# A change to a kernel

A Trainium2 kernel in Tile. Each change is traced through the code before it is run; then its result is given, and at the end why.

## The inputs

From the reference program:

~~~python
D_MODEL = 1024
BATCH = 1
SEQ = 512
DEPTH = 1
SB_HEADS = 8
SB_HEAD_DIM = 64
SB_WIDTH = SB_HEADS * SB_HEAD_DIM
MLA_HEADS = 8
MLA_NOPE_DIM = 64
MLA_ROPE_DIM = 32
MLA_V_DIM = 64
MLA_Q_RANK = 384
MLA_KV_RANK = 256
MLA_QK_DIM = MLA_NOPE_DIM + MLA_ROPE_DIM
MLA_WIDTH = MLA_HEADS * MLA_V_DIM
ROPE_THETA = 10000.0
Q_BLOCK = 128
N_GROUPS = 4
EXPERTS_PER_GROUP = 8
N_EXPERTS = N_GROUPS * EXPERTS_PER_GROUP
TOP_K_IN_GROUP = 2
D_EXPERT = 256
DEEPNORM_ALPHA = (2.0 * DEPTH) ** 0.25
DEEPNORM_BETA = (8.0 * DEPTH) ** -0.25
LN_EPS = 1e-5
RMS_EPS = 1e-6
IN_SPLITS = (SB_WIDTH, SB_WIDTH, SB_WIDTH, MLA_Q_RANK, MLA_KV_RANK, MLA_ROPE_DIM, D_MODEL, D_MODEL)
IN_COLS = sum(IN_SPLITS)
N_MOD = 6
kernel_name = "hybrid_sb_mla_hmoe_deepnorm_adaln"
~~~

## The kernel

This version passes the check below. Parts that the changes do not touch are left out, as marked.

~~~python
import math
from collections import deque
from contextlib import ExitStack
import concourse.bass as bass
import concourse.tile as tile
from concourse import mybir
from concourse.bass import ds
from concourse.bass_types import dram_disjoint_views
from concourse.masks import make_identity
from concourse._compat import with_exitstack
F32 = mybir.dt.float32
F32R = mybir.dt.float32r
BF16 = mybir.dt.bfloat16
I32 = mybir.dt.int32
# ... lines 15 to 17 left out
AX = mybir.AxisListType
PSUM = bass.MemoryType.PSUM
DRAM = bass.MemoryType.DRAM
P = 128
D = 1024
S = 512
NT = S // P
KD = D // P
H = 8
HP = H // 2
NE = 32
DE = 256
CAP = 64
NSLOT = 2 * S
NPAD = NSLOT + 64
NF, NTL = 6, 3
YO = 14 * 192 + 2 * 128 + 8 * 96 + 8 * 64
NOVR = 640
NY = YO + NOVR
# ... lines 37 to 40 left out
ALPHA = 2.0 ** 0.25
# ... lines 42 to 50 left out
def tile_layer(ctx: ExitStack, tc: tile.TileContext, x, c, positions, w_ada, b_ada, w_in, mla_q_norm_g, w_q_up,
# ... lines 52 to 55 left out
    PE, ACT, DVE, POOL, SP = nc.tensor, nc.scalar, nc.vector, nc.gpsimd, nc.sync
    def gran(tag, shape, dtype=F32, name=None):
        return mp.tile([P] + shape, dtype, name=name or tag, tag=tag, bufs=1)
# ... lines 59 to 65 left out
    def tmp(tag, shape, dtype=F32, name=None):
        return mp.tile([P] + shape, dtype, name=name or tag, tag=tag, bufs=2)
# ... lines 68 to 70 left out
    cp = ctx.enter_context(tc.tile_pool(name="cp", bufs=1))
    mp = ctx.enter_context(tc.tile_pool(name="mp", bufs=1))
    dr = ctx.enter_context(tc.tile_pool(name="dr", bufs=1, space=DRAM))
# ... lines 74 to 76 left out
    ident = cp.tile([P, P], F32, name="ident")
# ... lines 78 to 92 left out
    POOL.affine_select(triu, triu, [[1, P]], ALU.is_gt, 0.0, base=0, channel_multiplier=-1)
    onesb = cp.tile([P, P], BF16, name="onesb")
    POOL.memset(onesb, 1.0)
    onesf = cp.tile([P, P], F32, name="onesf")
# ... lines 97 to 106 left out
        u.row = row_
        row_ += P * u.ntl
    units = [pairs[0], pairs[1], pairs[2], quads[0], pairs[3], quads[1], pairs[4], pairs[5], pairs[6], pairs[7], quads[2], quads[3]]
    Ys = dr.tile([2 * S, D], F32, name="Ys")
    Yv = dr.tile([NOVR, D], F32, name="Yv")
    zero = [(y, lo) for y, n in ((Ys, 2 * S), (Yv, NOVR)) for lo in range(0, n, P)]
    def zero_fill(n):
        for y, lo in zero[:n]:
# ... lines 115 to 129 left out
    ps = tc.tile_pool(name="ps", bufs=1, space=PSUM)
    ps_ = ps.__enter__()
    def pt(tag, bufs, name):
        return ps_.tile([P, 512], F32, tag=tag, bufs=bufs, name=name)
# ... lines 134 to 164 left out
    rtx = cp.tile([P, 1280], F32, name="rtx")
# ... lines 166 to 198 left out
        ACT.activation(part(uh, j), px, AF.Identity, bias=sh1c[:, j:j + 1], scale=s1c[:, j:j + 1])
# ... lines 200 to 204 left out
        lo = tmp("wlo", [768], F32R, "w1l")
# ... lines 206 to 215 left out
    class Queue:
# ... lines 217 to 220 left out
        def ahead(self, i, ns=2):
            for n in range(i, min(i + 1 + ns, len(self.items))):
                it = self.items[n]
# ... lines 224 to 226 left out
            for n in range(i, min(i + ns, len(self.items))):
                it = self.items[n]
# ... lines 229 to 427 left out
    def split_kr():
        raw = raws["kr"]
        ext = raw[:, :, P:256]
        for lo, a, n in ((0, 0, 32), (32, 0, 32), (64, 0, 32), (96, 16, 16), (112, 0, 16)):
# ... lines 432 to 443 left out
    for i, key, off, lo, n in ((3, "d3", 0, C_KVD, 256), (4, "d3", P, C_KVD, 256), (0, "d0", 0, C_QD, 256), (1, "d0", P, C_QD, 256), (2, "d2", 0, C_QD + 256, P)):
# ... lines 445 to 453 left out
    with tc.manual_schedule(engines={mybir.EngineType.Activation}):
        fq.until("k3")
        ACT.activation(rtab, ang, AF.Sin, scale=rc[:, 2:3])
# ... lines 457 to 502 left out
    def attention(score, v, oh, ol, npull, lag, before=None):
# ... lines 504 to 523 left out
    def weights_sb(z, W):
        be = tmp("be", [512], F32, "be")
        al = tmp("al", [512], F32, "al")
# ... lines 527 to 649 left out
    def score_mla(h, i):
# ... lines 651 to 654 left out
        st = mp.tile([P, 4], F32, name="st", tag="st", bufs=4)
# ... lines 656 to 677 left out
    gate1, gate2 = gate[:, 0, :], gate[:, 1, :]
# ... lines 679 to 691 left out
    wg = rt2[:, 320:640].rearrange("p (k n) -> p k n", n=40)
# ... lines 693 to 722 left out
    xhd = dr.tile([S, D], F32, name="xhd")
    xnd = dr.tile([S // 2, D], F32, name="xnd")
# ... lines 725 to 746 left out
    stats = {}
    for t in range(NT):
        stats[t] = cp.tile([P, 2, 6], F32, name=f"stats{t}")
# ... lines 750 to 756 left out
        hi, lo = wo[nh, k // 4]
        mh, ml = mixh[:, k, t * P:(t + 1) * P], mixl[t // 2][:, k, (t % 2) * P:(t % 2 + 1) * P]
        for n, (u_, w_) in enumerate(((mh, hi), (ml, hi), (mh, lo))):
# ... lines 760 to 762 left out
    etags = ["B2", "B3", "G3", "G0", "G1", "W0", "raw", "raw", "R4", "R5", "W1", "B0", "Q1", "G2", "B1"]
    NG = len(etags)
    egran = {}
# ... lines 766 to 772 left out
    def gran_tile(i):
        sl = i % NG
        if sl not in egran:
# ... lines 776 to 778 left out
    def load_gran(i, eng=None):
# ... lines 780 to 782 left out
        sl = i % NG
        gran_tile(i)
        kw = {}
        if eng is not None:
            if ("n", e) not in gval:
                gval["n", e] = SP.value_load(cni[0:1, e:e + 1], min_val=0, max_val=S)
            kw = dict(cond=gval["n", e] > 0)
        if e < NF:
            wsel = lambda w_, k: w_[0, e].rearrange("(p k) f -> p k f", k=k)
        else:
            if ("e", e) not in gval:
                gval["e", e] = SP.value_load(eid[0:1, e:e + 1], min_val=0, max_val=NE - 1)
            er = gval["e", e]
            wsel = lambda w_, k: w_[0][ds(er, 1)].rearrange("a (p k) f -> (a p) k f", k=k)
        if q < 2:
            t = egran[sl].rearrange("p (s k f) -> p s k f", s=2, k=4)
            for s_, w_ in enumerate((w_exp_gate, w_exp_up)):
                SP.dma_start(t[:, s_], wsel(w_, KD)[:, 4 * q:4 * q + 4, :], **kw)
        else:
            t = egran[sl].rearrange("p (k d) -> p k d", k=2)
            SP.dma_start(t, wsel(w_exp_down, 2), **kw)
        ew[e, q] = t
    for nh, kh in ((0, 0), (0, 1), (1, 0), (1, 1)):
        fq.add("wo", load_wo(nh, kh), lambda: 0, lambda w: iter(()))
    fq.until("ymla")
    for nh, kh in ((0, 0), (0, 1)):
        load_wo(nh, kh)() if ("wo", nh, kh) not in raws else None
        split_wo(nh, kh)
    a4 = [pt(t, 2, f"o{n}") for n, t in enumerate(("z", "z", "t", "t"))]
# ... lines 812 to 814 left out
    for k in range(KD):
        if k == 4:
            split_wo(1, 0)
            lng1 = gran("W1", [2, D], F32, "lng1")
# ... lines 819 to 821 left out
            for n, v in enumerate((ln1_g, ln1_b)):
                SP.dma_start(lng1[:, n], v[0].partition_broadcast(P))
            ACT.activation(lng1, lng1, AF.Copy, scale=ALPHA)
# ... lines 825 to 833 left out
    for lo, us in ((0, pairs), (16, quads[0:3]), (28, quads[3:4])):
        POOL.iota(rtab_s[:, lo:lo + len(us) * us[0].nb], [[384, len(us)], [us[0].r, us[0].nb]], base=us[0].row, channel_multiplier=0,
                  allow_small_or_imprecise_dtypes=True)
    iot = cp.tile([P, P], F32, name="iot")
    POOL.iota(iot, [[1, P]], base=0, channel_multiplier=0, allow_small_or_imprecise_dtypes=True)
    pcol = cp.tile([P, 1], F32, name="pcol")
    POOL.iota(pcol, [[0, 1]], base=0, channel_multiplier=1, allow_small_or_imprecise_dtypes=True)
    kc = cp.tile([P, 36], F32, name="kc")
    for o, v in ((kc[:, 0:32], iot[:, 0:32]), (kc[:, 32:33], pcol)):
        POOL.tensor_scalar(o, v, -32768.0, float(NF) * 32768.0, ALU.mult, ALU.add)
        POOL.tensor_scalar(o, o, 0.0, None, ALU.max)
        POOL.tensor_tensor(o, o, v, ALU.subtract)
    POOL.tensor_copy(kc[:, 33:34], pcol)
    pcol1 = kc[:, 32:33]
    tcon = cp.tile([P, 8], F32, name="tcon")
    for t in range(NT):
        POOL.memset(tcon[:, 2 * t:2 * t + 2], float(P * t))
    mv = cp.tile([P, NT, 4], F32, name="mv")
# ... lines 852 to 860 left out
    def norm1(t):
        r = xr[t // 2][:, t % 2, :]
        m = mv[:, t, :]
        DVE.bn_aggr(m[:, 0:2], stats[t])
        ACT.activation(m[:, 2:3], m[:, 1:2], AF.Sqrt, bias=epsr[:, 1:2])
        DVE.reciprocal(m[:, 2:3], m[:, 2:3])
        DVE.scalar_tensor_tensor(m[:, 3:4], m[:, 0:1], -1.0, m[:, 2:3], ALU.mult, ALU.mult)
        DVE.scalar_tensor_tensor(c2, cs0, m[:, 3:4], cs1, ALU.mult, ALU.add)
    def norm1_out(t):
        r = xr[t // 2][:, t % 2, :]
        m = mv[:, t, :]
        v = tmp("wlo", [D], F32, "xh")
        ACT.activation(v.rearrange("p (k q) -> p k q", k=KD), r.rearrange("p (q k) -> p k q", k=KD), AF.Identity,
                       bias=m[:, 3:4], scale=m[:, 2:3])
        POOL.dma_start(xhd[t * P:(t + 1) * P, :], v)
        if t < 2:
            ACT.activation(r, r, AF.Identity, bias=m[:, 3:4], scale=m[:, 2:3])
    def norm1_affine(t):
        r = xr[t // 2][:, t % 2, :]
        for n, op in ((0, ALU.mult), (1, ALU.add)):
            DVE.tensor_tensor(r, r, lng1[:, n], op)
        POOL.dma_start(xnd[t * P:(t + 1) * P, :], r)
    def affine_t(dst, src, tag, name):
        for hh in range(2):
            px = pt(tag, 2, name)
            for k in range(4):
                PE.transpose(px[:, k * P:(k + 1) * P], src[:, (hh * 4 + k) * P:(hh * 4 + k + 1) * P], ident)
            for k in range(4):
                kk = hh * 4 + k
                if hh:
                    ACT.activation(dst(kk), px[:, k * P:(k + 1) * P], AF.Identity, bias=vc[:, 1, kk:kk + 1], scale=vc[:, 0, kk:kk + 1])
                else:
                    DVE.tensor_scalar(dst(kk), px[:, k * P:(k + 1) * P], vc[:, 0, kk:kk + 1], vc[:, 1, kk:kk + 1], ALU.mult, ALU.add)
    vTs, pls = {}, {}
    def route_half(t, hh):
        r = xr[t // 2][:, t % 2, :]
        if hh == 0:
            vTs[t] = tmp("whi", [KD, P], F32, "vT")
            pls[t] = pt("t", 2, "pl")
        px = pt("z", 2, "pu")
        for k in range(4):
            PE.transpose(px[:, k * P:(k + 1) * P], r[:, (hh * 4 + k) * P:(hh * 4 + k + 1) * P], ident)
        pv = px.rearrange("p (k n) -> p k n", k=4)
        DVE.tensor_copy(vTs[t][:, 4 * hh:4 * hh + 2, :], pv[:, 0:2])
        ACT.copy(vTs[t][:, 4 * hh + 2:4 * hh + 4, :], pv[:, 2:4])
        for k in range(4 * hh, 4 * hh + 4):
            PE.matmul(pls[t][:, 0:40], vTs[t][:, k, :], wg[:, k, :], start=(k == 0), stop=(k == KD - 1))
    def route(t):
        L = Lg[:, t, :]
        DVE.scalar_tensor_tensor(L, pls[t][:, 0:40], mv[:, t, 2:3], c2, ALU.mult, ALU.add)
# ... lines 911 to 913 left out
        DVE.tensor_scalar(ixf[:, t, 0:4], iot[:, 0:4], ixf[:, t, 0:1], NEG, ALU.not_equal, ALU.mult)
        el = L[:, 8:40].rearrange("p (g e) -> p g e", g=4)
        DVE.tensor_tensor(el, el, ixf[:, t, 0:4].unsqueeze(2).to_broadcast([P, 4, 8]), ALU.add)
# ... lines 917 to 919 left out
        for j in range(2):
            DVE.tensor_scalar(A[:, t, j, :], iot[:, 0:32], ixf[:, t, j:j + 1], None, ALU.is_equal)
# ... lines 922 to 925 left out
    ah = {t: pt("fil", 2, "oh") for t in range(2)}
# ... lines 927 to 929 left out
    for t in range(NT):
        a = ah[t] if t < 2 else pt("fil", 2, "oh")
# ... lines 932 to 950 left out
    with tc.manual_schedule(engines={mybir.EngineType.Pool}):
        norm1_out(NT - 1)
        POOL.memset(gran_tile(13)[0:1, 0:1], 0.0)
    def count(*ts):
        for t in ts:
# ... lines 956 to 963 left out
    with tc.manual_schedule(engines={mybir.EngineType.DVE}):
# ... lines 965 to 967 left out
        DVE.tensor_tensor(cnt[:, 1, :], cnt[:, 1, :], cnt[:, 0, :], ALU.subtract)
        DVE.tensor_scalar(cnt[:, 1, 2:32], cnt[:, 1, 2:32], cnt[:, 0, 1:2], None, ALU.subtract)
        rk = cp.tile([P, NT, 32], F32, name="rk")
        DVE.tensor_tensor(rk, prk[:, 0:128].rearrange("p (t e) -> p t e", t=NT), cnt[:, 1, :].unsqueeze(1).to_broadcast([P, NT, 32]), ALU.add)
        DVE.tensor_scalar(rk[:, :, 1], prk[:, 0:128].rearrange("p (t e) -> p t e", t=NT)[:, :, 1], -1.0, float(NSLOT - 1), ALU.mult, ALU.add)
        posf = cp.tile([P, NT, 2], F32, name="posf")
        pm_ = ring("w")[:, 0:2 * P].rearrange("p (t j e) -> p t j e", t=NT, j=2)
        DVE.tensor_tensor(pm_, A, rk.unsqueeze(2).to_broadcast([P, NT, 2, 32]), ALU.mult)
        DVE.reduce_sum(posf, pm_, axis=AX.X)
# ... lines 977 to 980 left out
        DVE.tensor_scalar(hlf[:, 0, :], hlf[:, 0, :], MAGIC, None, ALU.subtract)
        DVE.scalar_tensor_tensor(hlf[:, 1, :], hlf[:, 0, :], -float(P), pf8, ALU.mult, ALU.add)
        lo1 = tmp("al", [8, P], BF16, "lo1")
        DVE.tensor_tensor(lo1, iot.unsqueeze(1).to_broadcast([P, 8, P]), hlf[:, 1, :].unsqueeze(2).to_broadcast([P, 8, P]), ALU.is_equal)
        hi1 = cp.tile([P, 8, 3, 8], BF16, name="hi1")
        DVE.tensor_tensor(hi1[:, :, 0, :], iot[:, 0:8].unsqueeze(1).to_broadcast([P, 8, 8]), hlf[:, 0, :].unsqueeze(2).to_broadcast([P, 8, 8]), ALU.is_equal)
        DVE.tensor_scalar(hi1[:, :, 1, :], hi1[:, :, 0, :], pcol, None, ALU.mult)
        DVE.tensor_tensor(hi1[:, :, 2, :], hi1[:, :, 0, :], tcon.unsqueeze(2).to_broadcast([P, 8, 8]), ALU.mult)
# ... lines 989 to 992 left out
        gidx = cp.tile([P, 8], I32, name="gidx")
        gidx_at = DVE.tensor_tensor(gidx, gif[:, 0, :], gif[:, 1, :], ALU.add).ins
    fl = cp.tile([1, 16], I32, name="fl")
    posy = cp.tile([P, NT, 2], F32, name="posy")
    row0 = identb.bitcast(F32)[:, 0:32]
    yo = onesf.rearrange("p (a e) -> p a e", a=4)
    ks = ring("sc")
    k32 = ks[0:32].rearrange("p (a e) -> p a e", e=32)
    row = lambda ap, n: ap.unsqueeze(1).to_broadcast([32, n, 32])
    col = lambda ap, n: ap.unsqueeze(2).to_broadcast([32, n, 32])
    i32 = ident[0:32, 0:32]
    cols = kc[0:32]
    with tc.issue_after(gidx_at), tc.manual_schedule(engines={mybir.EngineType.DVE}):
        DVE.scalar_tensor_tensor(ks[:, 0:32], cnt[:, 0, :], 32.0, kc[:, 0:32], ALU.mult, ALU.add)
        DVE.tensor_tensor(k32[:, 1:3], cnt[0:32], row(i32, 2), ALU.mult)
        DVE.reduce_sum(cols[:, 34:36], k32[:, 1:3], axis=AX.X)
        DVE.tensor_scalar(cols[:, 32:33], cols[:, 34:35], 32.0, cols[:, 32:33], ALU.mult, ALU.add)
        DVE.tensor_scalar(k32[:, 3], k32[:, 0], cols[:, 32:33], None, ALU.is_gt)
        DVE.reduce_sum(cols[:, 0:1], k32[:, 3], axis=AX.X)
        DVE.tensor_scalar(k32[:, 4], iot[0:32, 0:32], cols[:, 0:1], None, ALU.is_equal)
        DVE.tensor_tensor(k32[:, 5:8], row(k32[:, 4], 3), col(cols[:, 33:36], 3), ALU.mult)
        PE.matmul(prk[:, 256:352], onesf[0:32], k32[:, 5:8], start=True, stop=True)
        DVE.tensor_tensor(k32[:, 8], k32[:, 4], rtab_s, ALU.mult)
        DVE.reduce_sum(cols[:, 1:2], k32[:, 8], axis=AX.X)
        DVE.tensor_tensor(k32[:, 8], i32, cols[:, 1:2].to_broadcast([32, 32]), ALU.mult)
        PE.matmul(prk[:, 352:384], onesf[0:32], k32[:, 8], start=True, stop=True)
        by_slot = prk[:, 256:352].rearrange("p (a e) -> p a e", a=3)
        DVE.tensor_copy(cni, by_slot[:, 1])
        DVE.tensor_reduce(fl[:, 0:8], cni[0:1, 0:16].rearrange("p (u b) -> p u b", b=2), AX.X, ALU.max)
        DVE.tensor_reduce(fl[:, 8:12], cni[0:1, 16:32].rearrange("p (u b) -> p u b", b=4), AX.X, ALU.max)
        DVE.tensor_copy(eid, by_slot[:, 0])
        for t in range(NTL):
            for lo, hi, r in ((0, 16, 64), (16, 32, 32)):
                DVE.tensor_scalar(sti[:, t, lo:hi], by_slot[:, 2, lo:hi], float(r * t), float(NSLOT), ALU.add, ALU.min)
        DVE.tensor_copy(row0, prk[:, 352:384])
    def y_rows():
        y2 = gate1[:, 0:512].rearrange("p (a t e) -> p a t e", a=4, t=NT)
        DVE.tensor_scalar(pcol1, pcol, 1.0, None, ALU.add)
        bc = lambda ap: ap.unsqueeze(1).to_broadcast([P, NT, 32])
        rk3, sel_, pm_ = y2[:, 0], y2[:, 1], y2[:, 2:4]
        DVE.tensor_scalar(yo[:, 0, :], cnt[:, 0, :], float(-CAP * NTL), 0.0, ALU.add, ALU.max)
        DVE.tensor_tensor_scan(yo[:, 1, :], yo[:, 0, :], yo[:, 0, :], 0.0, ALU.add, ALU.bypass)
        DVE.tensor_tensor(yo[:, 1, :], yo[:, 1, :], yo[:, 0, :], ALU.subtract)
        DVE.tensor_scalar(yo[:, 1, :], yo[:, 1, :], float(YO - CAP * NTL), None, ALU.add)
        DVE.tensor_scalar(yo[:, 3, :], row0, float(quads[0].row), None, ALU.is_ge)
        DVE.tensor_scalar(yo[:, 2, :], yo[:, 3, :], -32.0, 64.0, ALU.mult, ALU.add)
        DVE.tensor_scalar(yo[:, 3, :], yo[:, 3, :], 32.0, 64.0, ALU.mult, ALU.add)
        DVE.tensor_tensor(rk3, rk, bc(cnt[:, 1, :]), ALU.subtract)
        DVE.tensor_scalar(rk3[:, :, 1], rk[:, :, 1], -1.0, float(NSLOT - 1), ALU.mult, ALU.add)
        DVE.tensor_tensor(sel_, rk3, bc(yo[:, 2, :]), ALU.is_ge)
        DVE.tensor_tensor(pm_[:, 0], rk3, bc(yo[:, 2, :]), ALU.subtract)
        DVE.tensor_tensor(pm_[:, 0], pm_[:, 0], bc(yo[:, 2, :]), ALU.is_ge)
        DVE.tensor_tensor(pm_[:, 0], pm_[:, 0], sel_, ALU.add)
        DVE.tensor_tensor(pm_[:, 0], pm_[:, 0], bc(yo[:, 3, :]), ALU.mult)
        DVE.tensor_tensor(yo[:, 3, :], row0, yo[:, 1, :], ALU.subtract)
        DVE.tensor_tensor(pm_[:, 0], pm_[:, 0], bc(yo[:, 3, :]), ALU.add)
        DVE.tensor_scalar(sel_, rk3, float(CAP * NTL), None, ALU.is_lt)
        DVE.tensor_tensor(sel_, sel_, pm_[:, 0], ALU.mult)
        DVE.tensor_tensor(rk3, rk3, bc(yo[:, 1, :]), ALU.add)
        DVE.tensor_tensor(rk3, rk3, sel_, ALU.add)
        for j in range(2):
            DVE.tensor_tensor(pm_[:, j], A[:, :, j, :], rk3, ALU.mult)
            DVE.reduce_sum(posy[:, :, j], pm_[:, j], axis=AX.X)
    yix = msk_mla.bitcast(I32)[:, 0:NYT]
    yhl = msk_mla.bitcast(F32)[:, 40:56].rearrange("p (a n) -> p a n", a=2)
    trow = msk_mla.bitcast(F32)[:, 56:64]
    def y_index():
        p8 = posy.rearrange("p t j -> p (t j)")
        POOL.iota(trow.rearrange("p (t j) -> p t j", j=2), [[P, NT], [S, 2]], base=0, channel_multiplier=0, allow_small_or_imprecise_dtypes=True)
        DVE.tensor_scalar(yhl[:, 0, :], p8, 1.0 / P, -0.49609375, ALU.mult, ALU.add)
        DVE.tensor_scalar(yhl[:, 0, :], yhl[:, 0, :], MAGIC, None, ALU.add)
        DVE.tensor_scalar(yhl[:, 0, :], yhl[:, 0, :], MAGIC, None, ALU.subtract)
        DVE.scalar_tensor_tensor(yhl[:, 1, :], yhl[:, 0, :], -float(P), p8, ALU.mult, ALU.add)
        lo = gate1[:, 512:1024].bitcast(BF16).rearrange("p (n m) -> p n m", n=8)
        DVE.tensor_tensor(lo, iot.unsqueeze(1).to_broadcast([P, 8, P]), yhl[:, 1, :].unsqueeze(2).to_broadcast([P, 8, P]), ALU.is_equal)
        hi = gate1[:, 0:8 * NYT].bitcast(BF16).rearrange("p (n a c) -> p n a c", n=8, a=2)
        DVE.tensor_tensor(hi[:, :, 1, :], iot[:, 0:NYT].unsqueeze(1).to_broadcast([P, 8, NYT]), yhl[:, 0, :].unsqueeze(2).to_broadcast([P, 8, NYT]), ALU.is_equal)
        DVE.tensor_scalar(hi[:, :, 0, :], hi[:, :, 1, :], pcol1, None, ALU.mult)
        DVE.tensor_tensor(hi[:, :, 1, :], hi[:, :, 1, :], trow.unsqueeze(2).to_broadcast([P, 8, NYT]), ALU.mult)
        return lo, hi
    def y_index_out(lo, hi):
# ... lines 1074 to 1077 left out
        yf = gate1[:, 320:320 + 2 * NYT].rearrange("p (a n) -> p a n", a=2)
        DVE.tensor_scalar(yf[:, 0], px3[:, 0], 0.5, float(4 * NY), ALU.is_lt, ALU.mult)
        DVE.scalar_tensor_tensor(yf[:, 1], px3[:, 0], -1.0, yf[:, 0], ALU.add, ALU.add)
        DVE.tensor_tensor(yix, px3[:, 1], yf[:, 1], ALU.add)
    XAB = [gran(t, [4, NPAD], F32, f"X{t}") for t in ("RA", "RB")]
    for t in XAB:
        POOL.memset(t[:, :, NSLOT:NPAD], 0.0)
    xgs = {}
    def gather(*ns):
        for n in ns:
            xgs[n] = tmp("wlo" if n > 3 else "whi", [D], F32, "xg")
            POOL.indirect_dma_start(out=xgs[n], out_offset=None, in_=xhd[:, :],
                                    in_offset=bass.IndirectOffsetOnAxis(ap=gidx[:, n:n + 1], axis=0),
                                    bounds_check=S - 1, oob_is_err=False)
    def gathered(tags, *ns):
        for n in ns:
            affine_t(lambda k: XAB[k // 4][:, k % 4, n * P:(n + 1) * P], xgs[n], tags[n % len(tags)], "pxg")
    wt = cp.tile([P, NT, 7], F32, name="wt")
    eg = cp.tile([P, NT, 4], F32, name="eg")
    def combine_weights():
        DVE.tensor_tensor(eg, Lg[:, :, 0:4], gm[:, :, 0:1].to_broadcast([P, NT, 4]), ALU.subtract)
        ACT.activation(eg, eg, AF.Exp)
        DVE.reduce_sum(wt[:, :, 0], eg, axis=AX.X)
        DVE.tensor_tensor(wt[:, :, 1], em[:, :, 1], em[:, :, 0], ALU.subtract)
# ... lines 1102 to 1104 left out
        DVE.reciprocal(wt[:, :, 5], wt[:, :, 4])
        DVE.tensor_tensor(wt[:, :, 6], wt[:, :, 5], wt[:, :, 2], ALU.mult)
    w12 = (wt[:, :, 5], wt[:, :, 6])
    NOV, TOV, OV0 = 12, 5, CAP * NTL
    NB = 32 * TOV
    ov = cp.tile([P, NOV, 4], F32, name="ov")
    ovi = cp.tile([1, NOV, 2], I32, name="ovi")
    ovn = cp.tile([1, 1], I32, name="ovn")
    pq = posf[:, 0, :]
    with tc.issue_after(gidx_at):
        DVE.tensor_scalar(pq[:, 0:1], pcol, -2.0, float(CAP - 1), ALU.mult, ALU.add)
        DVE.memset(pq[:, 1:2], 1.0)
    ovt = gate1[:, 0:5 * 32 * TOV].rearrange("p (a e k) -> p a e k", a=5, e=32)
    def overflow_list():
        over = ovt
        for k in range(TOV):
            lim = float(OV0 + CAP * k)
            DVE.tensor_scalar(over[:, 0, :, k], cnt[:, 0, :], lim, None, ALU.is_gt)
            DVE.tensor_scalar(over[:, 2, :, k], cnt[:, 1, :], lim, None, ALU.add)
            DVE.memset(over[:, 2, 1, k:k + 1], float(NSLOT - CAP) - lim)
            DVE.tensor_scalar(over[:, 3, :, k], cnt[:, 0, :], lim, None, ALU.subtract)
            DVE.tensor_scalar(over[:, 4, :, k], yo[:, 1, :], lim - YO, None, ALU.add)
        has = over[:, 0].rearrange("p e k -> p (e k)")
        at = over[:, 1].rearrange("p e k -> p (e k)")
        DVE.tensor_tensor_scan(at, has, has, 0.0, ALU.add, ALU.bypass)
        DVE.tensor_copy(ovn, at[0:1, NB - 1:NB])
        DVE.tensor_tensor(at, at, has, ALU.mult)
    def overflow_item(j):
        over = ovt
        mp_ = tmp("al", [2, 32, TOV], F32, "mp_")
        mm, pr = mp_[:, 0], mp_[:, 1]
        DVE.tensor_scalar(mm, over[:, 1], float(j + 1), None, ALU.is_equal)
        for q, v in enumerate((iot[:, 0:32].unsqueeze(2).to_broadcast([P, 32, TOV]), over[:, 2], over[:, 3], over[:, 4])):
            DVE.tensor_tensor(pr, mm, v, ALU.mult)
            DVE.reduce_sum(ov[:, j, q:q + 1], pr, axis=AX.XY)
    MS = {mybir.EngineType.Pool, mybir.EngineType.SP, mybir.EngineType.PE}
    pgu, phT, py1 = [None] * 3, None, []
    xT, hs, hT, ys = {}, {}, {}, {}
    def xcopy(n, t):
        if n >= len(units) or t >= units[n].ntl:
            return
        u = units[n]
        if n == 0:
            xt = (rings["w"][0], rtx[:, 0:1024], rings["sc"][0])[t]
            xt = (xt.rearrange("p a n -> p (a n)") if t != 1 else xt).rearrange("p (k r) -> p k r", k=KD)
            for b in range(2):
                lo = NSLOT - (t + 1) * u.r if b else t * u.r
                for hh in range(2):
                    o, i = xt[:, 4 * hh:4 * hh + 4, u.r * b:u.r * (b + 1)], XAB[hh][:, :, lo:lo + u.r]
                    (ACT.copy if hh else DVE.tensor_copy)(o, i[:, :, ::-1] if b else i)
            xT[u, t] = xt
            return
        xt = tmp("wlo" if t else "whi", [KD, P], F32, f"xT{t}")
        eng = ACT if t else DVE
        for b, e in enumerate(u.es):
            o = eng.value_load(sti[0:1, t, e:e + 1], min_val=0, max_val=NSLOT)
            for hh in range(2):
                (ACT.copy if eng is ACT else eng.tensor_copy)(xt[:, 4 * hh:4 * hh + 4, u.r * b:u.r * (b + 1)], XAB[hh][:, :, ds(o, u.r)])
        xT[u, t] = xt
    def gate_up(u, t, ps_t, ks=range(KD)):
        for k in ks:
            for b, e in enumerate(u.es):
                rows = slice(u.r * b, u.r * (b + 1))
                PE.matmul(ps_t[rows, :], xT[u, t][:, k, rows], ew[e, k // 4][:, :, k % 4, :], start=(k == 0), stop=(k == KD - 1))
    def act_h(u, t, ps_t):
        if t >= u.ntl:
            return
        if t < 2:
            hs[u, t] = tmp("al", [2, DE], F32, "sl")
        sl = hs[u, min(t, 1)][:, t // 2, :]
        ACT.activation(sl, ps_t[:, 0:DE], AF.Silu)
        DVE.tensor_tensor(sl, ps_t[:, DE:2 * DE], sl, ALU.mult)
    def h_tr(u, t):
        o = 256 if t == 1 else 0
        h = hs[u, min(t, 1)][:, t // 2, :].rearrange("p (q k) -> p k q", k=2)
        for k in range(2):
            PE.transpose(phT[:, o + k * P:o + (k + 1) * P], h[:, k, :], ident)
    def h_copy(u, t):
        if t >= u.ntl:
            return
        o = 256 if t == 1 else 0
        if t < 2:
            hT[u, t] = tmp("be", [2, 2, P], F32, "hT")
        DVE.tensor_copy(hT[u, min(t, 1)][:, t // 2], phT[:, o:o + 256].rearrange("p (k n) -> p k n", k=2))
    def down(u, t, pys, nhs=(0, 1)):
        for nh in nhs:
            for k in range(2):
                for b, e in enumerate(u.es):
                    rows = slice(u.r * b, u.r * (b + 1))
                    PE.matmul(pys[nh][rows, :], hT[u, min(t, 1)][:, t // 2, k, rows],
                              ew[e, 2][:, k, nh * 512:(nh + 1) * 512], start=(k == 0), stop=(k == 1))
    yb = [rings["w"][0].rearrange("p a n -> p (a n)"), rings["sc"][0].rearrange("p a n -> p (a n)"), rtx[:, 0:1024]]
    def y_evac(u, t, pys):
        if t < u.ntl:
            y = yb[t]
            for nh in range(2):
                cols_ = slice(nh * 512, (nh + 1) * 512)
                DVE.tensor_tensor(y[:, cols_], pys[nh], gate2[:, cols_], ALU.mult)
    Yt = dram_disjoint_views(Ys, NYT)
    def scatter(y, c):
        POOL.indirect_dma_start(out=Yt[c][:, :], out_offset=bass.IndirectOffsetOnAxis(ap=yix[:, c:c + 1], axis=0), in_=y, in_offset=None,
                                bounds_check=2 * S - 1, oob_is_err=False)
    def y_store(u, ts):
        for t in ts:
            if t < u.ntl:
                scatter(yb[t], u.row // P + t)
    def tiles(u, f, run, t=1):
        if t < u.ntl:
            with tc.If(f > u.r * t):
                run(t)
# ... lines 1215 to 1258 stand in the diff
        with tc.issue_after(gidx_at):
            combine_weights()
        ACT.activation(warm, warm, AF.Silu)
        gather(0, 7, 1, 6)
        gathered("tz", 0, 7)
        xcopy(0, 0)
        ps0 = pt("fil", 2, "pgu0")
        gate_up(units[0], 0, ps0, range(2))
        gather(2, 5)
        gathered("tz", 1, 6)
        load_after(14)
        gather(3, 4)
        xcopy(0, 1)
        xcopy(0, 2)
        gate_up(units[0], 0, ps0, range(2, 5))
        pgu[1:3] = pt("av", 1, "pgu1"), pt("fil", 2, "pgu2")
        phT = pt("m", 1, "phT")
        for t in (pgu[1], pgu[2], phT):
            DVE.memset(t, 0.0)
        gathered("tz", 2, 5)
        gate_up(units[0], 0, ps0, range(5, KD))
        act_h(units[0], 0, ps0)
        fs = {}
        def more_tiles(n, q=(0, 1)):
            u = units[n]
            if u.ntl > 1:
                if n not in fs:
                    fs[n] = PE.value_load(fl[0:1, u.fl:u.fl + 1], min_val=0, max_val=S)
                tiles(u, fs[n], lambda t: gate_up(u, t, pgu[t], range(4 * q[0], 4 * q[-1] + 4)))
            for i in range(q[0] * u.nb, (q[-1] + 1) * u.nb):
# ... lines 1289 to 1291 left out
                act_h(u, 2, pgu[2])
        more_tiles(0)
        gathered("tz", 3)
        h_tr(units[0], 0)
        h_copy(units[0], 0)
        gathered("tz", 4)
        py1 = [pt("t", 2, f"py1_{n}") for n in range(2)]
        for t in range(3):
            xcopy(1, t)
        for t in py1:
            DVE.memset(t, 0.0)
        start.__exit__(None, None, None)
        for n, u in enumerate(units):
            more = n + 1 < len(units)
            un = units[n + 1] if more else None
            pipe = n > 0 and more and u.nb == 2 and un.nb == 2
            if pipe:
                ps0 = pt("fil", 2, "pgu0")
                gate_up(un, 0, ps0, range(4))
                h_tr(u, 0)
                h_copy(u, 0)
                gate_up(un, 0, ps0, range(4, KD))
                act_h(un, 0, ps0)
            if n not in fs:
                more_tiles(n)
            f = fs.get(n)
            if not more:
                last = tc.manual_schedule(engines={mybir.EngineType.DVE, mybir.EngineType.Activation})
                last.__enter__()
# ... lines 1321 to 1337 stand in the diff
            h_copy(u, 1)
            h_copy(u, 2)
            down(u, 0, py0, (1,))
            y_evac(u, 0, py0)
            if more and n:
                y_store(u, (0,))
            tiles(u, f, lambda t: down(u, t, py1 if t == 1 else pgu[1:3]))
            y_evac(u, 1, py1)
            y_evac(u, 2, pgu[1:3])
            if n == 0:
                y_rows()
                lohi = y_index()
            if n == 1:
                overflow_list()
            if 2 <= n < 2 + NOV // 2:
                overflow_item(2 * n - 4)
                overflow_item(2 * n - 3)
            for i in range(u.nb):
# ... lines 1356 to 1369 stand in the diff
                    more_tiles(1)
                    y_index_out(*lohi)
# ... lines 1372 to 1383 stand in the diff
            e.tensor_tensor(rs[t].rearrange("p (q k) -> p q k", k=KD), xv[:, t % 2, :].rearrange("p (k q) -> p q k", k=KD),
# ... lines 1385 to 1437 stand in the diff
        for t in range(NT):
            gt = gran(etags[10 + t], [2, D], F32, f"gt{t}")
            for j in range(2):
                SP.dma_start(gt[:, j, :], Ys[j * S + t * P:j * S + (t + 1) * P, :])
            gts.append(gt)
# ... lines 1443 to 1521 stand in the diff
        "w_router_expert", "b_router_expert", "w_exp_gate", "w_exp_up", "w_exp_down", "ln2_g", "ln2_b"]
def rope_constants():
    import numpy as np
    inv = (1.0 / (10000.0 ** (np.arange(0, 32, 2, dtype=np.float32) / np.float32(32.0)))).astype(np.float32)
    r = np.zeros((P, 4), np.float32)
    for p in range(P):
        r[p, 0] = inv[p % 16]
        r[p, 1] = 0.0 if p >= 96 else math.pi / 2
        r[p, 2] = -1.0 if 96 <= p < 112 else 1.0
        r[p, 3] = 0.0 if p >= 96 else 0.25
    return r
_OUTS = [((1, 512, 1024), "float32")]
def kernel(**inputs):
    import numpy as _np
    import concourse.bacc as _bacc
    from concourse.bass_utils import run_bass_kernel_spmd as _run
    nc = _bacc.Bacc("TRN2", target_bir_lowering=False, num_devices=1)
    arrays, args = {}, []
    for name in _INS + ["rope_const"]:
        a = rope_constants() if name == "rope_const" else _np.ascontiguousarray(inputs[name])
        arrays[f"in_{name}_dram"] = a
        args.append(nc.dram_tensor(f"in_{name}_dram", a.shape, mybir.dt.from_np(a.dtype), kind="ExternalInput").ap())
    for i, (shape, dtype) in enumerate(_OUTS):
        dt = mybir.dt.from_np(_np.dtype(dtype))
        args.append(nc.dram_tensor(f"out_{i}_dram", shape, dt, kind="ExternalOutput").ap())
    with tile.TileContext(nc) as tc:
        tile_layer(tc, *args)
    r = _run(nc, [arrays], core_ids=[0])
    got = tuple(r.results[0][f"out_{i}_dram"] for i in range(len(_OUTS)))
    return got[0]
~~~

## The check

Each version is built for the chip and then run in the instruction-level simulator with its race detector on. The run must end, and the outputs must be finite and agree with the reference within bounds. A version can fail by a data race, a semaphore race, a deadlock, NaN or inf, wrong values, a read of memory that it has not written, or a refusal by the build. The simulator fills memory that was never written with NaN and refuses most reads of bytes that still belong to an earlier tile. Tile gives a tile its slot at its first write; tiles of one tag take their slots in the order in which the code first writes them, while other ready work may be reordered; a deadlock over slots is found when the kernel is built.

## Change 1, to the kernel above

~~~diff
--- before.py
+++ after.py
@@ -1215,44 +1215,89 @@
                 tiles(u, f, run, t + 1)
     lng1, xv, *axr = (egran[i].rearrange("p (a d) -> p a d", a=2) for i in (6, 8, 7, 9))
     lng2 = [rtx[:, 0:D], None]
-    lrow, pick = [], cp.tile([36, 4], F32R, name="pick")
+    lr16 = rtx[0:16, 1024:1280]
+    acol = cp.tile([16, 1], F32, name="acol")
     def norm_rows():
-        raw = tmp("wlo", [D], F32, "lraw")
-        DVE.memset(raw[0:36], 0.0)
-        for lo in (0, 32):
-            for i, v in enumerate((ln2_g, ln2_b, ln1_g, ln1_b)):
-                POOL.dma_start(raw[lo + i:lo + i + 1], v)
-        lrow.append(raw)
-    def split_rows():
-        raw = lrow[0]
-        lrow[0] = tmp("wlo", [D], F32R, "lrow")
-        DVE.tensor_copy(lrow[0][0:36], raw[0:36])
-        DVE.tensor_tensor(lrow[0][32:36], raw[32:36], lrow[0][32:36].bitcast(F32), ALU.subtract)
-        DVE.tensor_tensor(pick, ident[0:36, 0:4], ident[0:36, 32:36], ALU.add)
+        for i, v in enumerate((ln2_g, ln2_b, ln1_g, ln1_b)):
+            SP.dma_start(lr16[4 * i:4 * i + 4], v[0].rearrange("(c n) -> c n", c=4))
+    def scale_rows():
+        DVE.reduce_sum(acol, ident[0:16, 8:16], axis=AX.X)
+        DVE.tensor_scalar(acol, acol, ALPHA - 1.0, 1.0, ALU.mult, ALU.add)
+        DVE.tensor_scalar(lr16, lr16, acol, None, ALU.mult)
     selw = gate1.rearrange("p (a t n) -> p a t n", a=2, t=NT)
-    def select_rows():
+    def select_rows(a):
         u, one = units[-1], rk.rearrange("p t e -> p (t e)")
-        POOL.tensor_scalar(onesf, iot, float(u.row), None, ALU.add)
-        for a in range(u.ntl):
-            if a:
-                POOL.tensor_scalar(onesf, onesf, float(P), None, ALU.add)
+        if a < u.ntl:
+            POOL.tensor_scalar(onesf, iot if a == 0 else onesf, float(u.row if a == 0 else P), None, ALU.add)
             for t in range(NT):
                 POOL.tensor_scalar(selw[:, a, t], onesf, posy[:, t, 0:1], w12[0][:, t:t + 1], ALU.is_equal, ALU.mult)
                 POOL.tensor_scalar(one, onesf, posy[:, t, 1:2], w12[1][:, t:t + 1], ALU.is_equal, ALU.mult)
                 POOL.tensor_tensor(selw[:, a, t], selw[:, a, t], one, ALU.add)
+    sel_ = []
+    dg = gate1.rearrange("p (t j n) -> p t j n", t=NT, j=2)
     def select_tr():
+        sel_.append(tmp("wlo", [2, NT, P], F32, "sely"))
         for a in range(units[-1].ntl):
             pse = pt("z", 2, "pse")
             for t in range(NT):
                 PE.transpose(pse[:, t * P:(t + 1) * P], selw[:, a, t], ident)
-            ACT.copy(sel_y[:, a].rearrange("p t n -> p (t n)"), pse)
-    sel_y = egran[1][:, D:2 * D].rearrange("p (a t n) -> p a t n", a=2, t=NT)
-    dg = egran[1][:, 0:D].rearrange("p (t j n) -> p t j n", t=NT, j=2)
-    def broadcast(v, dst, scale):
+            ACT.copy(sel_[0][:, a].rearrange("p t n -> p (t n)"), pse)
+    def diagonals():
+        for t in range(NT):
+            for j in range(2):
+                DVE.tensor_scalar(dg[:, t, j, :], ident, w12[j][:, t:t + 1], None, ALU.mult)
+    def broadcast(v, dst):
         for h in range(2):
             pb = pt("z", 2, "pb")
-            PE.matmul(pb, pick[:, v:v + 1].to_broadcast([36, P]), lrow[0][0:36, h * 512:(h + 1) * 512], start=True, stop=True)
-            ACT.activation(dst[:, h * 512:(h + 1) * 512], pb, AF.Copy, scale=scale)
+            for q in range(2):
+                r = 4 * v + 2 * h + q
+                PE.matmul(pb[:, q * 256:(q + 1) * 256], ident[0:16, r:r + 1].to_broadcast([16, P]), lr16, start=True, stop=True)
+            ACT.copy(dst[:, h * 512:(h + 1) * 512], pb)
+    def overflow():
+        total = nc.values_load(ovn[0:1, 0:1], min_val=0, max_val=NOV)
+        with tc.If(total > 0):
+            with tc.For_i(0, total) as it:
+                oe = SP.value_load(ovi[0:1, ds(it, 1), 0], min_val=0, max_val=NE - 1)
+                orow = POOL.value_load(ovi[0:1, ds(it, 1), 1], min_val=0, max_val=NSLOT)
+                wg, wu = (egran[i].rearrange("p (k f) -> p k f", k=KD) for i in (6, 7))
+                wd = egran[8].rearrange("p (k d) -> p k d", k=2)
+                for t, w_, n in ((wg, w_exp_gate, KD), (wu, w_exp_up, KD), (wd, w_exp_down, 2)):
+                    SP.dma_start(t, w_[0][ds(oe, 1)].rearrange("a (p k) f -> (a p) k f", k=n))
+                xt = tmp("al", [KD, 64], F32, "xto")
+                for hh in range(2):
+                    POOL.tensor_copy(xt[:, 4 * hh:4 * hh + 4, :], XAB[hh][:, :, ds(orow, 64)])
+                oix = mp.tile([P, 4], F32, name="oix", tag="st", bufs=4)
+                oii = mp.tile([P, 1], I32, name="oii", tag="st", bufs=4)
+                DVE.tensor_scalar(oix[:, 0:1], pq[:, 1:2], ov[:, ds(it, 1), 0], None, ALU.is_equal)
+                DVE.scalar_tensor_tensor(oix[:, 3:4], pq[:, 0:1], oix[:, 0:1], pcol, ALU.mult, ALU.add)
+                DVE.tensor_scalar(oix[:, 0:1], oix[:, 3:4], ov[:, ds(it, 1), 2], None, ALU.is_lt)
+                DVE.tensor_scalar(oix[:, 1:2], oix[:, 3:4], ov[:, ds(it, 1), 3], float(-4 * NY), ALU.add, ALU.add)
+                DVE.tensor_tensor(oix[:, 2:3], oix[:, 1:2], oix[:, 0:1], ALU.mult)
+                DVE.tensor_scalar(oii, oix[:, 2:3], float(4 * NY), None, ALU.add)
+                pg = pt("fil", 2, "pgo")
+                for n, w_ in enumerate((wg, wu)):
+                    for k in range(KD):
+                        PE.matmul(pg[0:64, n * DE:(n + 1) * DE], xt[:, k, :], w_[:, k, :], start=(k == 0), stop=(k == KD - 1))
+                sl = tmp("al", [2, DE], F32, "slo")
+                ACT.activation(sl[0:64, 0, :], pg[0:64, 0:DE], AF.Silu)
+                DVE.tensor_tensor(sl[0:64, 1, :], pg[0:64, DE:2 * DE], sl[0:64, 0, :], ALU.mult)
+                ph = pt("fil", 2, "pho")
+                for k in range(2):
+                    PE.transpose(ph[:, k * 64:(k + 1) * 64], sl[0:64, 1, :].rearrange("p (q k) -> p k q", k=2)[:, k, :], ident[0:64, 0:64])
+                hto = tmp("be", [2, 64], F32, "hto")
+                DVE.tensor_copy(hto, ph[:, 0:P].rearrange("p (k n) -> p k n", k=2))
+                yo = yb[0]
+                for nh in range(2):
+                    py = pt("m", 1, "pyo")
+                    for k in range(2):
+                        PE.matmul(py[0:64, :], hto[:, k, :], wd[:, k, nh * 512:(nh + 1) * 512], start=(k == 0), stop=(k == 1))
+                    DVE.tensor_tensor(yo[0:64, nh * 512:(nh + 1) * 512], py[0:64], gate2[0:64, nh * 512:(nh + 1) * 512], ALU.mult)
+                POOL.indirect_dma_start(out=Yv[:, :], out_offset=bass.IndirectOffsetOnAxis(ap=oii[0:64], axis=0), in_=yo[0:64], in_offset=None,
+                                        bounds_check=NOVR - 1, oob_is_err=False)
+            for i in range(NOVR // P):
+                yo = yb[1]
+                SP.dma_start(yo, Yv[i * P:(i + 1) * P, :])
+                scatter(yo, YO // P + i)
     with tc.manual_schedule(engines=MS):
         start = tc.manual_schedule(engines={mybir.EngineType.DVE, mybir.EngineType.Activation})
         start.__enter__()
@@ -1321,17 +1366,16 @@
             if n > 0 and not pipe:
                 h_tr(u, 0)
                 h_copy(u, 0)
-            if n == len(units) - 1:
-                for t in range(NT):
-                    for j in range(2):
-                        DVE.tensor_scalar(dg[:, t, j, :], ident, w12[j][:, t:t + 1], None, ALU.mult)
-                select_tr()
             xcopy(n + 2, 0)
-            if n == len(units) - 2:
-                split_rows()
             if n > 0:
                 xcopy(n + 1, 1)
                 xcopy(n + 1, 2)
+            if n == len(units) - 2:
+                select_tr()
+                lng2[1] = tmp("whi", [D], F32, "lng2")
+                broadcast(0, lng2[0])
+                broadcast(1, lng2[1])
+                diagonals()
             py0 = [pt("z", 2, f"py0_{n}") for n in range(2)]
             down(u, 0, py0, (0,))
             tiles(u, f, lambda t: h_tr(u, t))
@@ -1356,14 +1400,16 @@
                 load_gran(u.g0 + 2 * u.nb + NG + i, SP)
             if more and n:
                 y_store(u, (1, 2))
+            if n == len(units) - 2:
+                overflow()
+                SP.dma_start(axr[0], xnd.rearrange("(t p) d -> p t d", p=P))
+                SP.dma_start(xv, xhd[256:512, :].rearrange("(t p) d -> p t d", p=P))
             if more and not pipe:
                 ps0 = pt("fil", 2, "pgu0")
+                gate_up(un, 0, ps0, range(4))
                 if n == len(units) - 2:
-                    lng2[1] = tmp("whi", [D], F32, "lng2")
-                for k in range(4):
-                    gate_up(un, 0, ps0, (k,))
-                    if n == len(units) - 2:
-                        broadcast(k, (lng2[0], lng2[1], lng1[:, 0], lng1[:, 1])[k], 1.0 if k < 2 else ALPHA)
+                    for v in range(2):
+                        broadcast(2 + v, lng1[:, v])
                 gate_up(un, 0, ps0, range(4, KD))
                 act_h(un, 0, ps0)
                 if n == 0:
@@ -1372,12 +1418,11 @@
                     y_store(u, (0, 1, 2))
             if n == 2 + NOV // 2:
                 DVE.tensor_copy(ovi, ov[0:1, :, 0:2])
-            if n == len(units) - 2:
-                SP.dma_start(axr[0], xnd.rearrange("(t p) d -> p t d", p=P))
-                SP.dma_start(xv, xhd[256:512, :].rearrange("(t p) d -> p t d", p=P))
-            if n == 3 + NOV // 2:
+            if n == 1:
                 norm_rows()
-                select_rows()
+                scale_rows()
+            if 2 + NOV // 2 <= n < 4 + NOV // 2:
+                select_rows(n - 2 - NOV // 2)
         hc = [slice(h * 512, (h + 1) * 512) for h in range(2)]
         rs = [axr[t // 2][:, t % 2, :] for t in range(NT)]
         def scaled(e, t):
@@ -1385,53 +1430,7 @@
                             lng1[:, 0].rearrange("p (q k) -> p q k", k=KD), ALU.mult)
             for h in (1, 0):
                 e.tensor_tensor(rs[t][:, hc[h]], rs[t][:, hc[h]], lng1[:, 1, hc[h]], ALU.add)
-        scaled(DVE, 2)
         last.__exit__(None, None, None)
-    total = nc.values_load(ovn[0:1, 0:1], min_val=0, max_val=NOV)
-    with tc.If(total > 0):
-        with tc.For_i(0, total) as it:
-            oe = SP.value_load(ovi[0:1, ds(it, 1), 0], min_val=0, max_val=NE - 1)
-            orow = POOL.value_load(ovi[0:1, ds(it, 1), 1], min_val=0, max_val=NSLOT)
-            wg = gran(etags[2], [KD, DE], F32, "wgo")
-            wu = gran(etags[3], [KD, DE], F32, "wuo")
-            wd = gran(etags[4], [2, D], F32, "wdo")
-            for t, w_, n in ((wg, w_exp_gate, KD), (wu, w_exp_up, KD), (wd, w_exp_down, 2)):
-                SP.dma_start(t, w_[0][ds(oe, 1)].rearrange("a (p k) f -> (a p) k f", k=n))
-            xt = tmp("whi", [KD, 64], F32, "xto")
-            for hh in range(2):
-                POOL.tensor_copy(xt[:, 4 * hh:4 * hh + 4, :], XAB[hh][:, :, ds(orow, 64)])
-            oix = mp.tile([P, 4], F32, name="oix", tag="st", bufs=4)
-            oii = mp.tile([P, 1], I32, name="oii", tag="st", bufs=4)
-            DVE.tensor_scalar(oix[:, 0:1], pq[:, 1:2], ov[:, ds(it, 1), 0], None, ALU.is_equal)
-            DVE.scalar_tensor_tensor(oix[:, 3:4], pq[:, 0:1], oix[:, 0:1], pcol, ALU.mult, ALU.add)
-            DVE.tensor_scalar(oix[:, 0:1], oix[:, 3:4], ov[:, ds(it, 1), 2], None, ALU.is_lt)
-            DVE.tensor_scalar(oix[:, 1:2], oix[:, 3:4], ov[:, ds(it, 1), 3], float(-4 * NY), ALU.add, ALU.add)
-            DVE.tensor_tensor(oix[:, 2:3], oix[:, 1:2], oix[:, 0:1], ALU.mult)
-            DVE.tensor_scalar(oii, oix[:, 2:3], float(4 * NY), None, ALU.add)
-            pg = pt("fil", 2, "pgo")
-            for n, w_ in enumerate((wg, wu)):
-                for k in range(KD):
-                    PE.matmul(pg[0:64, n * DE:(n + 1) * DE], xt[:, k, :], w_[:, k, :], start=(k == 0), stop=(k == KD - 1))
-            sl = tmp("al", [2, DE], F32, "slo")
-            ACT.activation(sl[0:64, 0, :], pg[0:64, 0:DE], AF.Silu)
-            DVE.tensor_tensor(sl[0:64, 1, :], pg[0:64, DE:2 * DE], sl[0:64, 0, :], ALU.mult)
-            ph = pt("fil", 2, "pho")
-            for k in range(2):
-                PE.transpose(ph[:, k * 64:(k + 1) * 64], sl[0:64, 1, :].rearrange("p (q k) -> p k q", k=2)[:, k, :], ident[0:64, 0:64])
-            hto = tmp("be", [2, 64], F32, "hto")
-            DVE.tensor_copy(hto, ph[:, 0:P].rearrange("p (k n) -> p k n", k=2))
-            yo = tmp("wlo", [D], F32, "yo")
-            for nh in range(2):
-                py = pt("m", 1, "pyo")
-                for k in range(2):
-                    PE.matmul(py[0:64, :], hto[:, k, :], wd[:, k, nh * 512:(nh + 1) * 512], start=(k == 0), stop=(k == 1))
-                DVE.tensor_tensor(yo[0:64, nh * 512:(nh + 1) * 512], py[0:64], gate2[0:64, nh * 512:(nh + 1) * 512], ALU.mult)
-            POOL.indirect_dma_start(out=Yv[:, :], out_offset=bass.IndirectOffsetOnAxis(ap=oii[0:64], axis=0), in_=yo[0:64], in_offset=None,
-                                    bounds_check=NOVR - 1, oob_is_err=False)
-        for i in range(NOVR // P):
-            yo = tmp("wlo", [D], F32, "yv")
-            SP.dma_start(yo, Yv[i * P:(i + 1) * P, :])
-            scatter(yo, YO // P + i)
     ALL = MS | {mybir.EngineType.DVE, mybir.EngineType.Activation}
     with tc.manual_schedule(engines=ALL):
         gts = []
@@ -1443,79 +1442,74 @@
         ACT.activation(warm, dg[0:1, 0, 0, 0:1], AF.Sqrt, scale=0.0)
         sums = {(t, h): pt(b, n, "sums") for h, bs in ((0, (("fil", 2), ("fil", 2), ("m", 1), ("t", 2))),
                                                        (1, (("av", 1), ("z", 2), ("z", 2), ("t", 2)))) for t, (b, n) in enumerate(bs)}
+        for t in (2, 3):
+            scaled(POOL, t)
+        def add_x(t):
+            PE.matmul(sums[t, 1], ident, rs[t][:, hc[1]], start=True, stop=False)
         def add_sel(t, h, a=0):
-            PE.matmul(sums[t, h], sel_y[:, a, t], yb[a][:, hc[h]], start=(h == 0 and a == 0), stop=(h == 0))
-        def add_sel1(h, ts=range(NT)):
-            tiles(units[-1], fs[len(units) - 1], lambda a: [add_sel(t, h, a) for t in ts])
+            PE.matmul(sums[t, h], sel_[0][:, a, t], yb[a][:, hc[h]], start=(h == 0 and a == 0), stop=(h == 0))
+        def add_sel1(t):
+            tiles(units[-1], fs[len(units) - 1], lambda a: [add_sel(t, h, a) for h in range(2)])
+        def add_dg(t):
+            for j in range(2):
+                PE.matmul(sums[t, 1], dg[:, t, j, :], gts[t][:, j, hc[1]], start=False, stop=(j == 1))
+        def base(t):
+            DVE.tensor_tensor(sums[t, 0], rs[t][:, hc[0]], sums[t, 0], ALU.add)
         def add_y(t, j):
-            for h in range(2):
-                if h:
-                    PE.matmul(sums[t, h], dg[:, t, j, :], gts[t][:, j, hc[h]], start=False, stop=(j == 1))
-                else:
-                    o = rs[t][:, hc[h]]
-                    DVE.scalar_tensor_tensor(o, gts[t][:, j, hc[h]], w12[j][:, t:t + 1], o, ALU.mult, ALU.add)
-        def src(t, h):
-            return sums[t, h] if h else rs[t][:, hc[h]]
+            DVE.scalar_tensor_tensor(sums[t, 0], gts[t][:, j, hc[0]], w12[j][:, t:t + 1], sums[t, 0], ALU.mult, ALU.add)
         def moments(t):
             for h in range(2):
-                DVE.bn_stats(stats[t][:, h, :], src(t, h))
+                DVE.bn_stats(stats[t][:, h, :], sums[t, h])
             DVE.bn_aggr(mv[:, t, 0:2], stats[t])
             ACT.activation(mv[:, t, 2:3], mv[:, t, 1:2], AF.Sqrt, bias=epsr[:, 1:2])
         def scales(t):
             m = mv[:, t, :]
             DVE.reciprocal(m[:, 2:3], m[:, 2:3])
             DVE.scalar_tensor_tensor(m[:, 3:4], m[:, 0:1], -1.0, m[:, 2:3], ALU.mult, ALU.mult)
-        def normed(t, h):
-            ACT.activation(rs[t][:, hc[h]], src(t, h), AF.Identity, bias=mv[:, t, 3:4], scale=mv[:, t, 2:3])
-        def gain(e, t, h):
-            o = rs[t][:, hc[h]]
-            e.tensor_tensor(o, o, lng2[0][:, hc[h]], ALU.mult)
+        def normed(t, h, o):
+            ACT.activation(o, sums[t, h], AF.Identity, bias=mv[:, t, 3:4], scale=mv[:, t, 2:3])
+        def gain(e, t, h, i):
+            e.tensor_tensor(rs[t][:, hc[h]], i, lng2[0][:, hc[h]], ALU.mult)
         def shift(e, t, h):
             o = rs[t][:, hc[h]]
             e.tensor_tensor(o, o, lng2[1][:, hc[h]], ALU.add)
-        scaled(POOL, NT - 1)
-        def add_x(t):
-            PE.matmul(sums[t, 1], ident, rs[t][:, hc[1]], start=True, stop=False)
         add_x(0)
-        add_x(1)
         for t in range(NT):
             add_sel(t, 0)
-        add_sel1(0)
-        def base(t):
-            if t > 1:
+            if t:
                 add_x(t)
             add_sel(t, 1)
-            DVE.tensor_tensor(rs[t][:, hc[0]], rs[t][:, hc[0]], sums[t, 0], ALU.add)
-        for t in range(2):
-            base(t)
-            add_sel1(1, (t,))
+            add_sel1(t)
+            add_dg(t)
+        base(0)
         for t in range(NT):
-            for j in range(2):
-                add_y(t, j)
-            if t + 2 < NT:
-                base(t + 2)
-                add_sel1(1, (t + 2,))
+            add_y(t, 0)
+            if t:
+                scales(t - 1)
+                normed(t - 1, 0, sums[t - 1, 0])
+                dve1 = t == NT - 1
+                normed(t - 1, 1, sums[t - 1, 1] if dve1 else rs[t - 1][:, hc[1]])
+            add_y(t, 1)
+            if t + 1 < NT:
+                base(t + 1)
             moments(t)
             if t:
-                gain(DVE, t - 1, 0)
-                gain(POOL, t - 1, 1)
+                gain(DVE, t - 1, 0, sums[t - 1, 0])
+                if dve1:
+                    gain(DVE, t - 1, 1, sums[t - 1, 1])
+                else:
+                    gain(POOL, t - 1, 1, rs[t - 1][:, hc[1]])
                 for h in range(2):
                     shift(POOL, t - 1, h)
                 SP.dma_start(out[0][(t - 1) * P:t * P, :], rs[t - 1])
-            if t < NT - 1:
-                scales(t)
-                for h in range(2):
-                    normed(t, h)
         t = NT - 1
-        o = rs[t][:, hc[0]]
-        DVE.scalar_tensor_tensor(o, o, mv[:, t, 0:1], lng2[0][:, hc[0]], ALU.subtract, ALU.mult)
-        scales(t)
-        normed(t, 1)
-        DVE.scalar_tensor_tensor(o, o, mv[:, t, 2:3], lng2[1][:, hc[0]], ALU.mult, ALU.add)
-        SP.dma_start(out[0][t * P:, hc[0]], o)
-        gain(DVE, t, 1)
-        shift(DVE, t, 1)
-        SP.dma_start(out[0][t * P:, hc[1]], rs[t][:, hc[1]])
+        for h in range(2):
+            o = rs[t][:, hc[h]]
+            DVE.scalar_tensor_tensor(o, sums[t, h], mv[:, t, 0:1], lng2[0][:, hc[h]], ALU.subtract, ALU.mult)
+            if h == 0:
+                DVE.reciprocal(mv[:, t, 2:3], mv[:, t, 2:3])
+            DVE.scalar_tensor_tensor(o, o, mv[:, t, 2:3], lng2[1][:, hc[h]], ALU.mult, ALU.add)
+            SP.dma_start(out[0][t * P:, hc[h]], o)
     ps.__exit__(None, None, None)
 _INS = ["x", "c", "positions", "w_ada", "b_ada", "w_in", "mla_q_norm_g", "w_q_up", "mla_kv_norm_g", "w_kv_up",
         "w_branch_sb", "w_branch_mla", "w_out", "ln1_g", "ln1_b", "w_router_group", "b_router_group",
~~~

### Trace

1. Hunks in order.
- Hunk 1: `lrow`/`pick` give way to `lr16 = rtx[0:16, 1024:1280]` and `acol`. `select_rows` works per `a`. `sel_y` becomes a "wlo" tile. `dg` moves from `egran[1]` onto `gate1`, the same bytes as `selw`. `broadcast` issues two fp32 matmuls per "z" tile. The overflow block becomes `overflow()`, using `egran[6..8]`, tags "al", "be", "st", PSUM "fil", "m", and `yb[0]`, `yb[1]`.
- Hunk 2: `select_tr` and `diagonals` move to n=10, and `lng2[1]` ("whi") and two broadcasts move earlier within n=10.
- Hunk 3: `overflow()`, the loads of `axr[0]` and `xv`, and the `lng1` broadcasts at n=10.
- Hunk 4: `norm_rows`/`scale_rows` at n=1, `select_rows` at n=8 and 9.
- Hunk 5: `scaled(DVE, 2)` and the tail overflow block go.
- Hunk 6: the tail accumulates half 0 in PSUM `sums[t, 0]`, with new matmul order and engine split.

2. Units: `units` has 12 entries. Indices 3, 5, 10, 11 are quads. NOV//2 = 6, so `ovi` is copied at n=8, `select_rows(0)` runs at n=8, `select_rows(1)` at n=9, `overflow()` at n=10. `ovn` is written at n=1. Both inputs of the loop exist before it.

3. `lr16`: four SP DMAs fill partitions 0-3, 4-7, 8-11, 12-15 with 256 floats each, so all 16 rows are written. `acol` sums `ident[0:16, 8:16]`: 0 for rows 0-7, 1 for rows 8-15, giving 1 or ALPHA. Rows 8-15 are ln1_g and ln1_b, which had scale ALPHA before. In `broadcast`, r = 4v+2h+q selects chunk 2h+q and lands at column h·512+q·256; v=3, h=1, q=1 gives r=15, column 768. `yb[2]` and `lng2[0]` use `rtx[:, 0:1024]` only. `wg` comes from `rt2`, whose definition is left out; routing ends before n=1. The second `start=True` in `pb` clears bits only; the Trainium skill, PSUM — Partial Sum Buffer, states that data stays, and nothing accumulates here. DVE operands start at partition 0.

4. Does `gate1` get overwritten while in use? `y_index` uses it at n=0, `ovt` from n=1 to the last `overflow_item(11)` at n=7. `selw[:, 0]` (columns 0-511) is written at n=8, `selw[:, 1]` at n=9. At n=10 `select_tr()` reads both, then `diagonals()` writes all eight blocks. It is one tile, so Tile orders read before write. `dg` is read only in the tail. `onesf` aliases `yo`, last read in `overflow_list` at n=1, and `onesf` keeps its value from n=8 to n=9.

5. "wlo" slots (bufs=2). Before: at n=9 `xcopy(10, 1)` and then `lraw`; at n=10 `lrow`, then `xcopy(11, 1)`. Now: n=9 gives xT(10,1), n=10 gives xT(11,1), then `sely`. The YO constant, 8·64 for the last 8·… terms, and `range(2)` in `selw` indicate at most two tiles for `quads[3]`; the other quads (12 experts, 32 rows each, three tiles) hold 3·384 rows. YO = 2688+256+768+512: 8·96+8·64 does not fit 12+4 experts by slot, and the unit table is left out. If unit 10 has ntl=3, n=9 writes xT(10,1) and xT(10,2), both in "wlo", and both slots are taken.

6. Who releases them? `gate_up(u, t)` for t≥1 runs in `more_tiles`. At the top of trip n=10, `if n not in fs: more_tiles(n)` precedes `xcopy(11, 1)` and `select_tr`. So xT(10,1) and xT(10,2) are released before. Then xT(11,1) and `sely` take both slots; xT(11,2) does not exist, since `selw` has a=2 and the passing code looped `range(u.ntl)` over it. `sely` lives to the tail. Later "wlo" users were `yo`/`yv`, now replaced by `yb`. No third claimant remains in the printed lines.

7. "whi" slots: xT(10,0) from n=8, xT(11,0) from n=9. `xcopy(12, 0)` returns. With quads `pipe` is false at n=9, so `gate_up(units[10], 0)` runs at the end of n=9 and frees xT(10,0). `lng2[1]` takes that slot at n=10. The overflow `xt` moved to "al", so no cycle forms here.

8. `lng2[0]` aliases `yb[2]`. The broadcast now sits early in trip 10, before `y_evac(u, 2, pgu[1:3])`, which writes `yb[2] = rtx[:, 0:1024]` when `2 < u.ntl`. Before the change the broadcast came after `y_store(u, (1, 2))`. If `quads[2].ntl` is 3, ln2_g is overwritten by expert output, and every `gain` multiplies by the wrong row. The count from step 5 decides it. The iota uses stride 384 for `quads[0:3]` with r=32: a quad tile is 128 rows. YO = 4224 = 33 tiles. 14·192+2·128: seven pairs of 3 tiles and one pair of 2, 23 tiles. 8·96: eight experts with 3 tiles of 32, two quads, 6 tiles. 8·64: eight experts with 2 tiles, two quads, 4 tiles. With stride 384 over `quads[0:3]`, quads 0 and 1 have 3 tiles; `quads[3]` needs its own iota because `quads[2]` spans only 256. So `quads[2]` and `quads[3]` have ntl=2, the mismatch in step 5 is resolved, and `if t < u.ntl` in `y_evac` keeps units 10 and 11 off `yb[2]`.

9. Overflow granules. `egran[6,7,8]` must be dead after unit 10. With 3 granules per expert, unit 11 holds granules 84-95, slots 84 mod 15 = 9 to 14 and 0 to 5. Unit 10 holds 72-83, slots 12-14, 0-8. So 6, 7, 8 are free after `down` of unit 10. `axr[0]` (7), `xv` (8) and `lng1` (6) are written after `overflow()`. `axr[1]` (9) belongs to unit 11 until its gate_up, and is written only in the tail. The granule numbering itself is left out.

10. Slots inside the `If`. "fil" has 2 slots; `pgu[2]` is a "fil" tile first written by `DVE.memset`. Its uses are gated by ntl>2: `act_h` and `y_evac` return early, `tiles` stops at `t < u.ntl`. The last 3-tile unit is at most n=9, so it is released before the block. Even if held, `pg` and `ph` need care: `ph` is written after `pg`'s last read, so one slot suffices if the block needs only what is live at once. "m" has 1 slot, held by `phT`. Trip 11 runs `h_tr(u, 0)` and `h_copy(u, 0)` under `n > 0 and not pipe`, writing and reading `phT`. These come after `overflow()` in program order.

11. `py = pt("m", 1, "pyo")` is written inside the block at n=10. It needs the single "m" slot, which `phT` releases only after trip 11's `h_copy`. Trip 11's `h_tr` needs `hs` from `gate_up(un, 0, ps0)`, which follows the block on PE under `manual_schedule(engines=MS)`. It also follows in data: the block is a discrete unit that reads `yb[0]` users' bytes and precedes `down` of unit 11 on PE. So the `pyo` matmul waits for the `phT` release, and the release waits for PE transposes queued behind that matmul. In the passing version the block stood after the loop, when `phT` was dead. The slot is assigned at build, whatever `total` is at run time.

12. Tail, briefly. DVE ops take one PSUM tensor input, in place. POOL `gain` uses SBUF `rs`. `add_sel(t, 0, 1)` accumulates in its own bank per (t, h). `scales` runs for t=0..2, and t=3 gets its reciprocal at h=0. `base(t)` reads `rs` before `gain` writes it. Eight `sums` fill eight banks.

13. Weighing: the aliasing in steps 4, 8, 9 closes. The "m" slot cycle of step 11 holds on every schedule and should be met at build, ahead of any run-time fault. A different refusal, for a loop inside `manual_schedule`, is possible but not shown. The forecast is a deadlock over the "m" slot.

Verdict before the run: it deadlocks (chance of passing: 10 in 100).

### Result

The version deadlocked.

~~~text
DeadlockException: Deadlock detected!
Tile pyo_7524 (needed by I-7454, BassTileConditionalBlock from kernel.py::1258) is waiting for a slot of tag 'm' of pool 'ps' (bufs=1); all of that tag's slots are held by phT_4092.
If the tiles on a line above must be live at the same time, raise bufs= for their tag or give some of them another tag.
  line 1541, in kernel: with tile.TileContext(nc) as tc:
~~~

## Trying a fix

Step 11 found this: `pyo_7524`, needed by the conditional block, wants the one slot of tag `m`, held by `phT_4092` until trip 11. The repair tried here gives `pyo` another bank. Tag `z` fits: `py0` of unit 10 is evacuated before `overflow()`, and later `pb` tiles follow the block.

~~~diff
--- before.py
+++ after.py
@@ -1289,5 +1289,5 @@
                 yo = yb[0]
                 for nh in range(2):
-                    py = pt("m", 1, "pyo")
+                    py = pt("z", 2, "pyo")
                     for k in range(2):
                         PE.matmul(py[0:64, :], hto[:, k, :], wd[:, k, nh * 512:(nh + 1) * 512], start=(k == 0), stop=(k == 1))
~~~

At the block both `z` slots are releasable without any later instruction, and the two `pyo` tiles fill exactly two, so the cycle through `phT` is gone. PSUM stays at eight banks. `pgo` and `pho` still need `fil`, where `pgu[2]` is last used before the block if units 10 and 11 have two tiles. The main risk is a second fault in the moved block or the rewritten tail that the deadlock hid; it looks the less likely outcome. Chance of passing: 70 in 100.

The patched version passed the check.

The run confirms that moving `pyo` to tag "z" ends the deadlock, with `pho` left on "fil"; it was not made on a chip. The patch cures the fault for the check and keeps the overflow block at trip 10. It gives up nothing of the change; `pyo` now takes its turn with the `py0` and `pb` tiles of "z". The forecast's two-tile count for units 10 and 11 rests on the left-out unit table.

## Why change 1 failed

A tag with `bufs=1` passes its slot on only after the holder's last access, and program order counts in that: work traced after the waiting block, on an engine whose order is fixed, cannot run first to free the slot. Before the change the same `pyo` line was safe because its block stood after the loop, when `phT` was finished.

On "z", `y_evac(u, 0, py0)` of trip 10 is the last read of the `py0` tiles, and it precedes the block.

On a chip. The build stops while the instructions are being ordered, so no program exists and nothing reaches a chip.

The trace in hindsight. Steps 10 and 11 decided it. Step 5 is false in "hold 3·384 rows": YO's terms 8·96 + 8·64 give three-tile quads 0 and 1 and a two-tile `quads[2]`, 384 + 384 + 256 = 1024; step 8 corrected this. Step 5 also cites a `range(2)` in `selw`, whose line has `a=2` instead.

Step 11's "It also follows in data" is not borne out: `gate_up(un, 0, ps0, ...)` reads `xT` and granules that the block does not write. What holds it back is the program order on PE and the order of the "fil" tiles, in which `ps0` comes after `pgo` and `pho`.

Step 10's "so one slot suffices" was not tested by itself, but the patched version passed with `pgo` and `pho` both on "fil". Step 9 rested on left-out granule numbering, step 8 on the left-out unit table, step 3 on left-out `rt2`; the patched version leaves all three as they were and passed. It also keeps the loop inside `manual_schedule`, so the refusal that step 13 thought possible does not occur.

To carry over. When a block that allocates tiles is moved earlier into a loop, list for each tag it uses the tiles still live at the new position, above all long-lived tiles of a `bufs=1` tag that later trips access.
